# A change to a kernel

A Trainium2 kernel in Tile. Each change is traced through the code before it is run; then its result is given, and at the end why.

## The inputs

From the reference program:

~~~python
D_MODEL = 1024
BATCH = 1
SEQ = 256
DEPTH = 2
M_MLSTM = 512
MLSTM_HEADS = 4
MLSTM_HEAD_DIM = M_MLSTM // MLSTM_HEADS
CHUNK = 128
CONV_WIDTH = 5
FORGET_BIAS_LO = 3.0
FORGET_BIAS_HI = 6.0
M_FOURIER = 256
FOURIER_GROUPS = 4
FOURIER_GROUP_DIM = M_FOURIER // FOURIER_GROUPS
M_S5 = 256
S5_GROUP = 16
S5_GROUPS = M_S5 // S5_GROUP
S5_STATE = 64
DT_MIN = 1e-3
DT_MAX = 1e-1
N_BRANCHES = 3
D_FF = 4 * D_MODEL
EPS = 1e-6
OFF_Q = 0
OFF_K = OFF_Q + M_MLSTM
OFF_V = OFF_K + M_MLSTM
OFF_O = OFF_V + M_MLSTM
OFF_IG = OFF_O + M_MLSTM
OFF_FG = OFF_IG + 2 * MLSTM_HEADS
OFF_FOURIER = OFF_FG + 2 * MLSTM_HEADS
OFF_S5 = OFF_FOURIER + M_FOURIER
OFF_GATE = OFF_S5 + M_S5
N_IN = OFF_GATE + N_BRANCHES * D_MODEL
kernel_name = 'hybrid_mlstm_fnet_s5_encoder'
F32 = jnp.float32
~~~

The reference program's inputs, by name, type and shape:

~~~text
x: float32 [1, 256, 1024]
g_mix_pre: float32 [2, 1024]
g_mix_post: float32 [2, 1024]
g_ffn_pre: float32 [2, 1024]
g_ffn_post: float32 [2, 1024]
w_in: float32 [2, 1024, 5648]
b_in: float32 [2, 5648]
conv_w: float32 [2, 5, 1024]
conv_b: float32 [2, 1024]
mlstm_norm_g: float32 [2, 512]
w_up_mlstm: float32 [2, 512, 1024]
w_up_fourier: float32 [2, 256, 1024]
s5_lam_re: float32 [2, 2, 16, 64]
s5_lam_im: float32 [2, 2, 16, 64]
s5_log_dt: float32 [2, 2, 16]
s5_b_re: float32 [2, 2, 16, 64, 16]
s5_b_im: float32 [2, 2, 16, 64, 16]
s5_c_re: float32 [2, 2, 16, 16, 64]
s5_c_im: float32 [2, 2, 16, 16, 64]
s5_d: float32 [2, 16, 16]
w_glu: float32 [2, 256, 2048]
b_glu: float32 [2, 2048]
w_out: float32 [2, 1024, 1024]
w_ffn1: float32 [2, 1024, 4096]
w_ffn2: float32 [2, 4096, 1024]
~~~

## The kernel

This version passes the check below. Parts that the changes do not touch are left out, as marked.

~~~python
import math
from contextlib import ExitStack
import numpy as np
import concourse.bass as bass
import concourse.tile as tile
from concourse import mybir
from concourse._compat import with_exitstack
F32 = mybir.dt.float32
F32R = mybir.dt.float32r
AF = mybir.ActivationFunctionType
ALU = mybir.AluOpType
P = 128
D = 1024
S = 256
NT = S // P
DEPTH = 2
NK = D // P
NH = 4
DH = 128
M_ML = NH * DH
M_FO = 256
# ... lines 22 to 27 left out
D_FF = 4 * D
EPS = 1e-6
OFF_Q = 0
OFF_V = 2 * M_ML
OFF_O = OFF_V + M_ML
OFF_IG = OFF_O + M_ML
OFF_FG = OFF_IG + 2 * NH
OFF_FO = OFF_FG + 2 * NH
OFF_S5 = OFF_FO + M_FO
OFF_GATE = OFF_S5 + M_S5
N_IN = OFF_GATE + 3 * D
NIGF = OFF_S5 - OFF_IG
JN = S // 2
CW = 5
# ... lines 42 to 46 left out
INV_2PI = 1.0 / (2.0 * math.pi)
# ... lines 48 to 53 stand in the diff
C_M2 = C_JT + JN
# ... lines 55 to 57 left out
NCST = C_HP + 2
def shape_constants():
# ... lines 60 to 65 left out
    same = (p[:, None] // FO_DIM) == (p[None, :] // FO_DIM)
# ... lines 67 to 80 left out
    c[:, C_M8] = p < NH
    c[:, C_M8 + 1] = p >= NH
    c[:, C_HP] = math.pi / 2
# ... lines 84 to 90 stand in the diff
    ROFF[_n] = _o
# ... lines 92 to 94 left out
def encoder_kernel(ctx: ExitStack, tc: tile.TileContext, a: dict, out: bass.AP, dbg=None):
# ... lines 96 to 99 left out
    wp = ctx.enter_context(tc.tile_pool(name="wp", bufs=3))
    bp = ctx.enter_context(tc.tile_pool(name="bp", bufs=7))
    tp = ctx.enter_context(tc.tile_pool(name="tp", bufs=8))
    sp = ctx.enter_context(tc.tile_pool(name="sp", bufs=2))
    mmp = ctx.enter_context(tc.tile_pool(name="mmp", bufs=4, space=PSUM))
    accp = ctx.enter_context(tc.tile_pool(name="accp", bufs=4, space=PSUM))
    dp = ctx.enter_context(tc.tile_pool(name="dp", bufs=2, space=DRAM))
    uid = [0]
    def nm(s):
        uid[0] += 1
        return f"{s}_{uid[0]}"
    def mm_ps():
        return mmp.tile([P, 512], F32, tag="mm", name=nm("mm"))
    def acc_ps():
        return accp.tile([P, 512], F32, tag="acc", name=nm("acc"))
    def ring(shape, dt=F32):
        return bp.tile(shape, dt, tag="ring", name=nm("ring"))
    def t1k(shape=None, dt=F32):
        return tp.tile(shape or [P, S], dt, tag="t1k", name=nm("t1k"))
    def small(shape, tag, bufs=2):
        return sp.tile(shape, F32, tag=tag, name=nm(tag), bufs=bufs)
    def per(shape, name, dt=F32):
        return cp.tile(shape, dt, tag=name, name=name)
    act = nc.scalar.activation
    V = nc.vector
    G = nc.gpsimd
    stt = V.scalar_tensor_tensor
    mm = nc.tensor.matmul
    def dump(name, ap):
        if dbg is not None and name in dbg:
            nc.sync.dma_start(dbg[name], ap)
    x_sb = per([P, NT, D], "x_sb")
    xin = a["x"]
    for t in range(NT):
        nc.sync.dma_start(x_sb[:, t, :], xin[0, t * P:(t + 1) * P, :])
    cst = per([P, NCST], "cst")
    nc.scalar.dma_start(cst, a["cst"])
# ... lines 137 to 142 stand in the diff
    QT = per([P, 2, 2, 2, 2, P], "QT")
    Wt = per([P, 2, 2, 2 * NGP, 2, GC], "Wt")
    Kbd = per([P, 2, 2, 4, 32], "Kbd")
    tabC = per([P, 2 * NGP, JN], "tabC")
    tabS = per([P, 2 * NGP, JN], "tabS")
# ... lines 148 to 170 stand in the diff
            for c in range(2):
# ... lines 172 to 189 stand in the diff
        V.tensor_scalar(k, xin, 1.0 / math.log(2.0), MAGIC, ALU.mult, ALU.add)
        V.tensor_scalar(k, k, MAGIC, None, ALU.subtract)
        stt(r, k, -LN2_1, xin, ALU.mult, ALU.add)
# ... lines 193 to 201 left out
    def log1p_cols(o, e, shape, tag):
# ... lines 203 to 209 left out
        for n in (11, 9, 7, 5, 3):
# ... lines 211 to 251 stand in the diff
            nc.scalar.dma_start(rows[o:o + n, :], src)
        b = a["b_in"]
        put("s5b", b[l, OFF_S5:OFF_GATE].rearrange("(r c) -> r c", c=P))
        put("qkb", b[l, OFF_Q:OFF_V].rearrange("(r c) -> r c", c=P))
        put("ob", b[l, OFF_O:OFF_IG].rearrange("(r c) -> r c", c=P))
        put("gb", b[l, OFF_GATE:N_IN].rearrange("(r c) -> r c", c=P))
# ... lines 258 to 265 stand in the diff
        transpose(ps[:, :NROW], rows[:NROW, :], NROW)
        c = per([P, NROW], f"pc{l}")
        V.tensor_copy(c, ps[:, :NROW])
        ch = per([P, NROW], f"pch{l}")
        V.tensor_scalar(ch, c, 0.5, None, ALU.mult)
        pc.append(c)
        pch.append(ch)
    def col(l, name, i=0, n=1, half=False):
        t = pch[l] if half else pc[l]
        return t[:, ROFF[name] + i:ROFF[name] + i + n]
    def s5_rows():
# ... lines 277 to 287 left out
        nc.scalar.dma_start(lim, a["s5_lam_im"].rearrange("l d (gp g) p -> (l d gp) (g p)", g=2))
# ... lines 289 to 294 stand in the diff
        dtb = dt.unsqueeze(2).broadcast_to([R, 2, NST])
        V.tensor_tensor(b3(X), b3(lre), dtb, ALU.mult)
        V.tensor_tensor(b3(th), b3(lim), dtb, ALU.mult)
        tn = rt("tn")
        act(tn, X, AF.Tanh, scale=0.5)
# ... lines 300 to 303 left out
        stt(E, tn, 2.0, om, ALU.mult, ALU.mult)
# ... lines 305 to 310 stand in the diff
        stt(r, kk, -TWO_PI_3, r, ALU.mult, ALU.add)
        V.tensor_scalar(r, r, SIN_MAX, -SIN_MAX, ALU.min, ALU.max)
        s1 = rt("s1")
        sh = rt("sh")
        act(s1, r, AF.Sin)
        act(sh, r, AF.Sin, scale=0.5)
# ... lines 317 to 322 left out
        stt(lm1, cm1, 1.0, E, ALU.add, ALU.mult)
        V.tensor_add(lm1, lm1, cm1)
        V.tensor_scalar(stk[:, 2, :], lm1, 1.0, None, ALU.add)
# ... lines 326 to 331 stand in the diff
        V.tensor_mul(d2, lim, lim)
# ... lines 333 to 335 left out
        n2 = rt("n2")
# ... lines 337 to 342 left out
        V.tensor_sub(n1, n1, n2)
        V.tensor_mul(stk[:, 1, :], n1, den)
        ps = acc_ps()
# ... lines 346 to 351 stand in the diff
        wb = pcol(5).unsqueeze(2).broadcast_to([P, W16, JN])
        jb = cst[:, C_JT:C_JT + JN].unsqueeze(1).broadcast_to([P, W16, JN])
        G.tensor_tensor(tabC, wb, jb, ALU.mult)
        V.tensor_scalar(tabS, tabC, MAGIC, None, ALU.add)
        V.tensor_scalar(tabS, tabS, MAGIC, None, ALU.subtract)
        G.tensor_tensor(tabC, tabC, tabS, ALU.subtract)
# ... lines 358 to 363 stand in the diff
        tm = buf[:, 1536:2048].rearrange("p (r g c) -> p r g c", r=2, c=GC)
        for i, n in enumerate(("s5_b_re", "s5_b_im")):
            nc.sync.dma_start(braw[:, i], a[n][l].rearrange("d (gp g) p c -> (g p) (d gp) c", g=2))
        def cmul(ore, oim, ar, ai, br, bi, t1, t2, conj=False):
# ... lines 368 to 372 left out
            G.tensor_tensor(oim, t1, t2, ALU.subtract if conj else ALU.add)
        def bc(i):
# ... lines 375 to 380 stand in the diff
            for t in range(2):
# ... lines 382 to 409 stand in the diff
                    for g4 in range(4):
                        g = d * NGP + ct * 4 + g4
# ... lines 412 to 414 left out
        V.tensor_tensor(Kbd.rearrange("p d c g k -> p (d c) g k"),
                        kp[:, :P].rearrange("p (q k) -> p q k", k=32).unsqueeze(2).broadcast_to([P, 4, 4, 32]),
                        cst[:, C_M4:C_M4 + 4].unsqueeze(1).unsqueeze(3).broadcast_to([P, 4, 4, 32]), ALU.mult)
        for d in range(2):
# ... lines 419 to 431 stand in the diff
                    for tau in range(2):
# ... lines 433 to 439 stand in the diff
                            elif d == 0:
                                mm(bp4[g4][:, o + 1:o + JN], w, zsT[rows, ct, 1, 0:JN - 1], start=False, stop=True,
                                   skip_group_check=True)
# ... lines 443 to 475 stand in the diff
            for e in range(2):
                mm(yv[:, ct, e, :], Kbd[:, 1 - e, ct].rearrange("p g k -> p (g k)"), zsT[:, ct, e, :],
                   start=(ct == 0 and e == 0), stop=False, skip_group_check=True)
        for d in range(2):
            for ct in range(2):
                for e in range(2):
                    for r in range(2):
                        for g4 in range(4):
# ... lines 484 to 492 stand in the diff
            act(q, y, AF.Square)
# ... lines 494 to 497 left out
            stt(g, q, 1.0, y, ALU.add, ALU.mult)
            ej = lambda t: t.rearrange("p (e j) -> p e j", e=2)
# ... lines 500 to 550 stand in the diff
        act(ab, fgv, AF.Abs)
# ... lines 552 to 561 stand in the diff
        kw = dict(skip_group_check=True)
        mm(cps[:, 0:4], le, nl[:, 0, 0:4], start=True, stop=True, **kw)
# ... lines 564 to 570 left out
        r8 = small([P, NT, 8], "r8", 1)
# ... lines 572 to 577 left out
        M8 = sp.tile([8, S], F32, tag="M8", name=nm("M8"), bufs=1)
        Mf = sp.tile([8, S], F32, tag="Mf", name=nm("Mf"), bufs=1)
# ... lines 580 to 590 stand in the diff
        for t in range(NT):
            transpose(cps2[:, t * 8:t * 8 + 8], M8[:, t * P:(t + 1) * P], 8)
# ... lines 593 to 599 stand in the diff
                go = gi if t == d else Gx[d]
# ... lines 601 to 640 stand in the diff
            for jt in range(NT):
                mm(sps[jt][:, :S], qk[:, NH + h, jt * P:(jt + 1) * P], qk[:, h, :], start=True, stop=True)
            pt = {}
            for d in range(2):
                for jt in range(NT):
# ... lines 646 to 655 stand in the diff
                    js = [j for j in range(NT) if (j <= t if d == 0 else j >= t)]
                    for i, j in enumerate(js):
# ... lines 658 to 662 left out
                V.tensor_tensor(rd, rd, em[:, t].rearrange("p (d h) -> p d h", d=2)[:, :, h], ALU.max)
                V.reciprocal(rd, rd)
# ... lines 665 to 673 stand in the diff
        for t in range(NT):
            for h in range(NH):
# ... lines 676 to 692 stand in the diff
                transpose(ps[:, t * P:(t + 1) * P], hm[:, t, h, :])
            og = t1k()
# ... lines 695 to 706 stand in the diff
            hi, lo = wo[k]
# ... lines 708 to 727 stand in the diff
                        k == 0, k == 1)
                for i, pp in ((1, p2), (0, p1)):
                    for k in range(2):
                        o = i * 2 * P + c * P
                        mm3(pp[:, :S], gu[0][:, k, o:o + P], gu[1][:, k, o:o + P], yg[0][:, k, :], yg[1][:, k, :],
# ... lines 733 to 739 stand in the diff
                act(s2, p2[:, :S], AF.Tanh, scale=0.5, bias=col(l, "bg", 8 + n, half=True))
                z1 = t1k()
# ... lines 742 to 745 left out
                m_ = t1k()
                stt(m_, th3[0][:, n, :], 1.0, pm[:, :S], ALU.add, ALU.mult)
# ... lines 748 to 815 stand in the diff
def kernel(**inputs):
# ... lines 817 to 819 left out
    arrays, aps = {}, {}
    host = {n: np.ascontiguousarray(inputs[n]) for n in _INS}
    host["cst"] = shape_constants()
    for n, v in host.items():
# ... lines 824 to 830 stand in the diff
~~~

## The check

Each version is built for the chip and then run in the instruction-level simulator with its race detector on. The run must end, and the outputs must be finite and agree with the reference within bounds. A version can fail by a data race, a semaphore race, a deadlock, NaN or inf, wrong values, a read of memory that it has not written, or a refusal by the build. The simulator fills memory that was never written with NaN and refuses most reads of bytes that still belong to an earlier tile. Tile gives a tile its slot at its first write; tiles of one tag take their slots in the order in which the code first writes them, while other ready work may be reordered; a deadlock over slots is found when the kernel is built. The race detector takes semaphore waits and drains, with what follows from them, as order. Queue order serves between TensorE's matmuls and transposes, except in the row-tile case below; on another engine it does not order a compute instruction's write after an earlier compute instruction's read, whatever the distance. It also counts as data races, when nothing orders them, two engines on one PSUM bank and 32-partition quadrant, reads included; two matmuls from different row tiles of one tiling mode into one bank and quadrant; and two Pool instructions in which different Q7 cores both read or both write the same 16 partitions, the cores being counted from each operand's start partition. A wait on an engine's compute instruction covers its earlier compute instructions. Most reads of SBUF or PSUM bytes last written under another tensor's name are refused, padding included.

## Change 1, to the kernel above

~~~diff
--- before.py
+++ after.py
@@ -48,6 +48,7 @@
 MAGIC = 12582912.0
 SIN_MAX = 3.1415925
 SIN_TURN = 6.2831850
+ROOT_D = math.sqrt(D)
 GELU_C = math.sqrt(2.0 / math.pi)
 C_ID, C_LE, C_GE, C_CD, C_SD, C_CS = 0, 128, 256, 384, 512, 640
 C_JT = C_CS + 2 * 2 * S
@@ -84,7 +85,7 @@
     c[:, C_HP + 1] = -0.5
     return c.astype(np.float32)
 ROWS = [("s5b", 2), ("qkb", 8), ("ob", 4), ("gb", 24), ("cw", 40), ("cb", 8), ("ng", 4),
-        ("gm", 8), ("gf", 8), ("bg", 16), ("sd", 2)]
+        ("bg", 16), ("sd", 2)]
 ROFF = {}
 _o = 0
 for _n, _c in ROWS:
@@ -137,6 +138,7 @@
     ident = cst[:, C_ID:C_ID + P]
     ones = per([P, P], "ones")
     G.memset(ones, 1.0)
+    junk = per([P, 512], "junk", mybir.dt.bfloat16)
     hT = [per([P, NK, S], f"hT{i}", F32R) for i in range(2)]
     v_sb = per([P, NT, NH, DH + 1], "v_sb")
     G.memset(v_sb[:, :, :, DH:DH + 1], 1.0)
@@ -148,23 +150,37 @@
     par = per([P, 6, 32], "par")
     def transpose(o, i, k=P):
         nc.tensor.transpose(o, i, cst[:k, C_ID:C_ID + k])
-    def wunit(pieces, shape):
+    def wunit(pieces, shape, in_ring=False):
         raw = wp.tile(shape, F32, tag="raw", name=nm("raw"))
-        hi = wp.tile(shape, F32R, tag="whi", name=nm("whi"))
-        lo = wp.tile(shape, F32R, tag="wlo", name=nm("wlo"))
+        if in_ring:
+            both = ring([P, 2] + shape[1:], F32R)
+            hi, lo = both[:, 0], both[:, 1]
+        else:
+            hi = wp.tile(shape, F32R, tag="whi", name=nm("whi"))
+            lo = wp.tile(shape, F32R, tag="wlo", name=nm("wlo"))
         for dst, src in pieces:
             nc.sync.dma_start(dst(raw), src)
         act(hi, raw, AF.Copy)
         V.tensor_sub(lo, raw, hi.bitcast(F32))
         return hi, lo
-    def wcols(w, k0, kn, c0, cn):
+    def wcols(w, k0, kn, c0, cn, in_ring=False):
         return wunit([(lambda r: r, w[k0 * P:(k0 + kn) * P, c0:c0 + cn].rearrange("(k p) c -> p k c", p=P))],
-                     [P, kn, cn])
+                     [P, kn, cn], in_ring)
     def mm3(o, lhi, llo, rhi, rlo, start, stop):
         mm(o, lhi, rhi, start=start, stop=False)
         mm(o, lhi, rlo, start=False, stop=False)
         mm(o, llo, rhi, start=False, stop=stop)
-    def wstat_pair(w, c0, nk, ahi, alo, kper=4):
+    side = []
+    def tick(budget):
+        while side and budget > 0:
+            try:
+                budget -= next(side[0])
+            except StopIteration:
+                side.pop(0)
+    def flush():
+        while side:
+            tick(1e9)
+    def wstat_pair(w, c0, nk, ahi, alo, kper=4, budget=0.0):
         ps = [mm_ps() for _ in range(2)]
         for k0 in range(0, nk, kper):
             hi, lo = wcols(w, k0, kper, c0, 2 * P)
@@ -172,18 +188,57 @@
                 for k in range(kper):
                     mm3(ps[c][:, :S], hi[:, k, c * P:(c + 1) * P], lo[:, k, c * P:(c + 1) * P],
                         ahi[:, k0 + k, :], alo[:, k0 + k, :], k0 + k == 0, k0 + k == nk - 1)
+            tick(budget)
         return ps
-    def rstd_of(ss, n):
-        if n == 2:
-            s1 = small([P, 1], "rs1")
-            G.tensor_tensor(s1, ss[:, 0:1], ss[:, 1:2], ALU.add)
-        else:
-            s1 = ss[:, 0:1]
-        s2 = small([P, 1], "rs2")
-        G.tensor_scalar(s2, s1, 1.0 / D, EPS, ALU.mult, ALU.add)
-        s3 = small([P, 1], "rs3")
+    def rstd_of(ss):
+        s2 = small([P, 1], "rs2", 4)
+        G.tensor_scalar(s2, ss[:, 0:1], ss[:, 1:2], D * EPS, ALU.add, ALU.add)
+        s3 = small([P, 1], "rs3", 4)
         G.tensor_tensor(s3, s2, cst[:, C_HP + 1:C_HP + 2], ALU.pow)
         return s3
+    def half(c):
+        return slice(c * 512, (c + 1) * 512)
+    def w2k():
+        return sp.tile([P, 512], F32, tag="w2k", name=nm("w2k"), bufs=4)
+    def prenorm(t, g):
+        ss = small([P, 2], "ss", 4)
+        for c in range(2):
+            act(junk, x_sb[:, t, half(c)], AF.Square, accum_out=ss[:, c:c + 1])
+        rs = rstd_of(ss)
+        for c in range(2):
+            h = w2k()
+            stt(h, x_sb[:, t, half(c)], rs, g[:, half(c)], ALU.mult, ALU.mult)
+            ps = acc_ps()
+            for k in range(4):
+                transpose(ps[:, k * P:(k + 1) * P], h[:, k * P:(k + 1) * P])
+            o = [hT[i][:, c * 4:(c + 1) * 4, t * P:(t + 1) * P] for i in range(2)]
+            p3 = ps.rearrange("p (k q) -> p k q", k=4)
+            act(o[0], p3, AF.Copy, scale=ROOT_D)
+            stt(o[1], p3, ROOT_D, o[0].bitcast(F32), ALU.mult, ALU.subtract)
+    def postnorm(t, ps, g, store=False):
+        ss = small([P, 2], "ss", 4)
+        fg = []
+        for c in range(2):
+            act(junk, ps[c], AF.Square, accum_out=ss[:, c:c + 1])
+            f = w2k()
+            stt(f, ps[c], ROOT_D, g[:, half(c)], ALU.mult, ALU.mult)
+            fg.append(f)
+        rs = rstd_of(ss)
+        for c in range(2):
+            xv = x_sb[:, t, half(c)]
+            stt(xv, fg[c], rs, xv, ALU.mult, ALU.add)
+            if store:
+                nc.sync.dma_start(out[0, t * P:(t + 1) * P, half(c)], xv)
+    def load_gains(gpre, gpost):
+        gg = ring([P, 2, D])
+        for i, src in enumerate((gpre, gpost)):
+            if src is not None:
+                nc.sync.dma_start(gg[:, i, :], src.partition_broadcast(P))
+        return gg
+    def bcast_load(tag, src, n):
+        tl = sp.tile([P, n], F32, tag=tag, name=nm(tag), bufs=1)
+        nc.sync.dma_start(tl, src.partition_broadcast(P))
+        return tl
     def exp_cols(o, xin, shape, tag):
         k, r, p = (small(shape, f"{tag}{i}", 1) for i in range(3))
         ki = sp.tile(shape, mybir.dt.int32, tag=f"{tag}i", name=nm("ki"), bufs=1)
@@ -211,41 +266,9 @@
             stt(p, p, 1.0 / n, q, ALU.add, ALU.mult)
         V.tensor_scalar(p, p, 2.0, 2.0, ALU.mult, ALU.add)
         V.tensor_mul(o, p, s)
-    def prenorm(t, gcol):
-        ss = small([P, 2], "ss")
-        for c in range(2):
-            junk = sp.tile([P, 512], F32, tag="w2k", name=nm("junk"), bufs=3)
-            act(junk, x_sb[:, t, c * 512:(c + 1) * 512], AF.Square, accum_out=ss[:, c:c + 1])
-        rs = rstd_of(ss, 2)
-        for c in range(2):
-            h = sp.tile([P, 512], F32, tag="w2k", name=nm("hn"), bufs=3)
-            V.tensor_scalar(h, x_sb[:, t, c * 512:(c + 1) * 512], rs, None, ALU.mult)
-            ps = acc_ps()
-            for k in range(4):
-                transpose(ps[:, k * P:(k + 1) * P], h[:, k * P:(k + 1) * P])
-            for k in range(4):
-                kk = c * 4 + k
-                g = gcol[:, kk:kk + 1]
-                act(hT[0][:, kk, t * P:(t + 1) * P], ps[:, k * P:(k + 1) * P], AF.Copy, scale=g)
-                stt(hT[1][:, kk, t * P:(t + 1) * P], ps[:, k * P:(k + 1) * P], g,
-                    hT[0][:, kk, t * P:(t + 1) * P].bitcast(F32), ALU.mult, ALU.subtract)
-    def postnorm(t, ps, gbc):
-        ss = small([P, 2], "ss")
-        for c in range(2):
-            junk = sp.tile([P, 512], F32, tag="w2k", name=nm("junk"), bufs=3)
-            act(junk, ps[c], AF.Square, accum_out=ss[:, c:c + 1])
-        rs = rstd_of(ss, 2)
-        for c in range(2):
-            y = sp.tile([P, 512], F32, tag="w2k", name=nm("pn"), bufs=3)
-            stt(y, ps[c], rs, gbc[:, c * 512:(c + 1) * 512], ALU.mult, ALU.mult)
-            V.tensor_add(x_sb[:, t, c * 512:(c + 1) * 512], x_sb[:, t, c * 512:(c + 1) * 512], y)
-    def bcast_load(tag, src, n):
-        tl = sp.tile([P, n], F32, tag=tag, name=nm(tag), bufs=1)
-        nc.sync.dma_start(tl, src.partition_broadcast(P))
-        return tl
     pc, pch = [], []
     def load_columns(l):
-        rows = sp.tile([P, P], F32, tag="prow", name=nm("prow"), bufs=1)
+        rows = w2k()[:, 0:P]
         def put(name, src):
             o = ROFF[name]
             n = dict(ROWS)[name]
@@ -258,8 +281,6 @@
         put("cw", a["conv_w"][l].rearrange("w (r c) -> (w r) c", c=P))
         put("cb", a["conv_b"][l].rearrange("(r c) -> r c", c=P))
         put("ng", a["mlstm_norm_g"][l].rearrange("(r c) -> r c", c=P))
-        put("gm", a["g_mix_pre"][l].rearrange("(r c) -> r c", c=P))
-        put("gf", a["g_ffn_pre"][l].rearrange("(r c) -> r c", c=P))
         put("bg", a["b_glu"][l].rearrange("(r c) -> r c", c=P))
         put("sd", a["s5_d"][l].rearrange("g c -> (g c)").rearrange("(r c) -> r c", c=P))
         ps = acc_ps()
@@ -289,6 +310,7 @@
         nc.scalar.dma_start(ld, a["s5_log_dt"].rearrange("l d (gp g) -> (l d gp) g", g=2))
         dt = rt("dt", 2)
         exp_cols(dt, ld, [R, 2], "ex")
+        yield 3.0
         X = rt("X")
         th = rt("th")
         b3 = lambda t: t.rearrange("r (g p) -> r g p", g=2)
@@ -305,6 +327,7 @@
         kk = rt("kk")
         V.tensor_scalar(kk, th, INV_2PI, MAGIC, ALU.mult, ALU.add)
         V.tensor_scalar(kk, kk, MAGIC, None, ALU.subtract)
+        yield 1.0
         r = rt("r")
         stt(r, kk, -TWO_PI_1, th, ALU.mult, ALU.add)
         stt(r, kk, -TWO_PI_2, r, ALU.mult, ALU.add)
@@ -326,6 +349,7 @@
         V.tensor_mul(stk[:, 3, :], mag, s1)
         V.tensor_mul(stk[:, 4, :], mag, mag)
         V.tensor_scalar(stk[:, 5, :], r, INV_2PI, None, ALU.mult)
+        yield 1.5
         den = rt("den")
         d2 = rt("d2")
         V.tensor_mul(den, lre, lre)
@@ -346,6 +370,7 @@
         for i in range(6):
             transpose(ps[:, i * R:(i + 1) * R], stk[:, i, :], R)
         V.tensor_copy(par, ps[:, :6 * R])
+        yield 1.5
     def s5_tables(l):
         W16 = 2 * NGP
         pcol = lambda i: par[:, i, l * W16:(l + 1) * W16]
@@ -358,6 +383,7 @@
         act(tabS, tabC, AF.Sin, scale=SIN_TURN)
         act(tabC, tabC, AF.Abs)
         act(tabC, tabC, AF.Sin, scale=-SIN_TURN, bias=cst[:, C_HP:C_HP + 1])
+        yield 2.0
         buf = ring([P, 2048])
         braw = buf[:, 0:512].rearrange("p (r g c) -> p r g c", r=2, c=GC)
         bb = buf[:, 512:1536].rearrange("p (r t g c) -> p r t g c", r=2, t=2, c=GC)
@@ -375,6 +401,7 @@
             return pcol(i).unsqueeze(2).broadcast_to([P, W16, GC])
         cmul(bb[:, 0, 0], bb[:, 1, 0], bc(0), bc(1), braw[:, 0], braw[:, 1], tm[:, 0], tm[:, 1])
         cmul(bb[:, 0, 1], bb[:, 1, 1], bc(2), bc(3), bb[:, 0, 0], bb[:, 1, 0], tm[:, 0], tm[:, 1])
+        yield 0.5
         Qbd = ring([P, 2, 2, W16, 2, GC])
         m2 = cst[:, C_M2:C_M2 + 2].unsqueeze(1).unsqueeze(3).broadcast_to([P, W16, 2, GC])
         for r in range(2):
@@ -382,28 +409,31 @@
                 G.tensor_tensor(Qbd[:, r, t], bb[:, r, t].unsqueeze(2).broadcast_to([P, W16, 2, GC]), m2, ALU.mult)
         for r in range(2):
             for t in range(2):
-                ps = acc_ps()
+                ps = mm_ps()
                 for q in range(4):
                     transpose(ps[:, q * P:(q + 1) * P], Qbd[:, r, t, q * 4:(q + 1) * 4])
                 act(QT[:, r, t], ps, AF.Copy)
+        yield 0.5
         crow = ring([P, 2, 4, 2, NST])
         for i, n in enumerate(("s5_c_re", "s5_c_im")):
             src = a[n][l].rearrange("d g c p -> (d g c) p").rearrange("(q r) p -> r q p", r=P)
             for dup in range(2):
                 nc.sync.dma_start(crow[:, i, :, dup, :], src)
         for r in range(2):
-            ps = acc_ps()
+            ps = mm_ps()
             for q in range(4):
                 transpose(ps[:, q * P:(q + 1) * P], crow[:, r, q])
             mk = cst[:, C_M2 + 2 * r:C_M2 + 2 * r + 2].unsqueeze(1).unsqueeze(3).broadcast_to([P, W16, 2, GC])
             V.tensor_tensor(Wt[:, r, 0], ps.rearrange("p (g h c) -> p g h c", h=2, c=GC), mk, ALU.mult)
+        yield 1.0
         tw = ring([P, 2, W16, 32])
         f3 = lambda t: t.rearrange("p g h c -> p g (h c)")
         def bc32(i):
             return pcol(i).unsqueeze(2).broadcast_to([P, W16, 32])
         cmul(f3(Wt[:, 0, 1]), f3(Wt[:, 1, 1]), bc32(2), bc32(3), f3(Wt[:, 0, 0]), f3(Wt[:, 1, 0]),
              tw[:, 0], tw[:, 1], conj=True)
-        kp = acc_ps()
+        yield 0.5
+        kp = mm_ps()
         for d in range(2):
             for ct in range(2):
                 for r in range(2):
@@ -419,13 +449,13 @@
             for ct in range(2):
                 kv = Kbd[:, d, ct].rearrange("p g k -> p (g k)")
                 stt(kv, ident, col(l, "sd", ct), kv, ALU.mult, ALU.add)
-    def s5_branch(l, zsT):
-        t1 = ring([P, 4, 2, 2, JN])
-        t2 = ring([P, 4, 2, 2, JN])
-        Z = [ring([P, 4, 2, 2, JN]) for _ in range(2)]
+        yield 1.5
+    def s5_branch(l, zsT, yg, Z):
         for d in range(2):
             tc4 = tabC[:, d * NGP:(d + 1) * NGP].rearrange("p (c g) j -> p g c j", g=4)
             ts4 = tabS[:, d * NGP:(d + 1) * NGP].rearrange("p (c g) j -> p g c j", g=4)
+            rot = lambda t, g4: t[:, g4].unsqueeze(2).broadcast_to([P, 2, 2, JN])
+            v4 = lambda t: t.rearrange("p (c r j) -> p c r j", c=2, r=2)
             bp4 = [acc_ps() for _ in range(4)]
             for ct in range(2):
                 for r in range(2):
@@ -433,7 +463,7 @@
                         for g4 in range(4):
                             rows = slice(32 * g4, 32 * g4 + 32)
                             o = (ct * 2 + r) * JN
-                            w = QT[rows, r, tau, d * 2 + ct] if False else QT[rows, r, tau, d, ct, :]
+                            w = QT[rows, r, tau, d, ct, :]
                             if tau == 0:
                                 mm(bp4[g4][:, o:o + JN], w, zsT[rows, ct, d, :], start=True, stop=False,
                                    skip_group_check=True)
@@ -443,33 +473,33 @@
                             else:
                                 mm(bp4[g4][:, o:o + JN - 1], w, zsT[rows, ct, 0, 1:JN], start=False, stop=True,
                                    skip_group_check=True)
-            for g4 in range(4):
-                bv = bp4[g4].rearrange("p (c r j) -> p c r j", c=2, r=2)
-                cb = tc4[:, g4].unsqueeze(2).broadcast_to([P, 2, 2, JN])
-                sb = ts4[:, g4].unsqueeze(2).broadcast_to([P, 2, 2, JN])
-                V.tensor_tensor(t1[:, g4], bv, cb, ALU.mult)
-                V.tensor_tensor(t2[:, g4], bv, sb, ALU.mult)
-            part = lambda t, r: t[:, :, :, r, :].rearrange("p g c j -> p (g c) j")
+                    yield 0.3
             zz = Z[d]
             plus, minus = (ALU.add, ALU.subtract) if d == 0 else (ALU.subtract, ALU.add)
-            V.tensor_tensor(part(zz, 0), part(t1, 0), part(t2, 1), plus)
-            V.tensor_tensor(part(zz, 1), part(t1, 1), part(t2, 0), minus)
             for g4 in range(4):
+                zg = zz[:, g4]
+                t1, t2 = v4(w2k()), v4(w2k())
+                V.tensor_tensor(t1, v4(bp4[g4]), rot(tc4, g4), ALU.mult)
+                V.tensor_tensor(t2, v4(bp4[g4]), rot(ts4, g4), ALU.mult)
+                yield 1.2
+                V.tensor_tensor(zg[:, :, 0], t1[:, :, 0], t2[:, :, 1], plus)
+                V.tensor_tensor(zg[:, :, 1], t1[:, :, 1], t2[:, :, 0], minus)
                 for ct in range(2):
                     g = l * 2 * NGP + d * NGP + ct * 4 + g4
                     rho = par[:, 4, g:g + 1].broadcast_to([P, JN])
                     for r in range(2):
-                        zv = zz[:, g4, ct, r, :]
+                        zv = zg[:, ct, r, :]
                         if d == 1:
                             zv = zv[:, ::-1]
                         V.tensor_tensor_scan(zv, rho, zv, 0.0, ALU.mult, ALU.add)
-            for g4 in range(4):
-                cb = tc4[:, g4].unsqueeze(2).broadcast_to([P, 2, 2, JN])
-                sb = ts4[:, g4].unsqueeze(2).broadcast_to([P, 2, 2, JN])
-                V.tensor_tensor(t1[:, g4], zz[:, g4], cb, ALU.mult)
-                V.tensor_tensor(t2[:, g4], zz[:, g4], sb, ALU.mult)
-            V.tensor_tensor(part(zz, 0), part(t1, 0), part(t2, 1), minus)
-            V.tensor_tensor(part(zz, 1), part(t1, 1), part(t2, 0), plus)
+                yield 1.5
+                t1, t2 = v4(w2k()), v4(w2k())
+                V.tensor_tensor(t1, zg, rot(tc4, g4), ALU.mult)
+                V.tensor_tensor(t2, zg, rot(ts4, g4), ALU.mult)
+                yield 1.2
+                V.tensor_tensor(zg[:, :, 0], t1[:, :, 0], t2[:, :, 1], minus)
+                V.tensor_tensor(zg[:, :, 1], t1[:, :, 1], t2[:, :, 0], plus)
+                yield 0.7
         yp = acc_ps()
         yv = yp.rearrange("p (c e j) -> p c e j", c=2, e=2)
         for ct in range(2):
@@ -484,9 +514,7 @@
                             g = d * NGP + ct * 4 + g4
                             mm(yv[32 * g4:32 * g4 + 32, ct, e, :], Wt[:, r, e if d == 0 else 1 - e, g],
                                Z[d][:, g4, ct, r, :], start=False, stop=(d == 1 and r == 1), skip_group_check=True)
-        yg = [per([P, 2, S], f"yg{i}", F32R) if l == 0 else yg_t[i] for i in range(2)]
-        if l == 0:
-            yg_t.extend(yg)
+        yield 0.0
         for ct in range(2):
             y = yp[:, ct * S:(ct + 1) * S]
             q = t1k()
@@ -500,51 +528,8 @@
             tok = lambda t: t.rearrange("p (j e) -> p e j", e=2)
             act(tok(yg[0][:, ct]), ej(g), AF.Copy, scale=0.5)
             stt(tok(yg[1][:, ct]), ej(g), 0.5, tok(yg[0][:, ct]).bitcast(F32), ALU.mult, ALU.subtract)
-        return yg
-    yg_t = []
-    qk_scale = 0.25 * DH ** -0.5
-    def mixer(l):
-        w = a["w_in"][l]
-        hhi, hlo = hT
-        bc_igf = bcast_load("bcigf", a["b_in"][l, OFF_IG:OFF_S5], NIGF)
-        bc_v = bcast_load("bcv", a["b_in"][l, OFF_V:OFF_O], M_ML)
-        zf = per([P, NT, NIGF], "zf") if l == 0 else zf_t[0]
-        if l == 0:
-            zf_t.append(zf)
-        igf = [wcols(w, 4 * i, 4, OFF_IG, NIGF) if False else None for i in range(2)]
-        units = [wunit([(lambda r: r, w[k0 * P:(k0 + 3) * P if k0 < 6 else D, OFF_IG:OFF_S5]
-                         .rearrange("(k p) c -> p k c", p=P))], [P, min(3, NK - k0), NIGF]) for k0 in (0, 3, 6)]
-        for t in range(NT):
-            ps = mm_ps()
-            for k in range(NK):
-                hi, lo = units[k // 3]
-                mm3(ps[:, :NIGF], hhi[:, k, t * P:(t + 1) * P], hlo[:, k, t * P:(t + 1) * P],
-                    hi[:, k % 3, :], lo[:, k % 3, :], k == 0, k == NK - 1)
-            V.tensor_add(zf[:, t, :], ps[:, :NIGF], bc_igf)
-        zsT = per([P, 2, 2, JN], "zsT") if l == 0 else zs_t[0]
-        if l == 0:
-            zs_t.append(zsT)
-        ps = wstat_pair(w, OFF_S5, NK, hhi, hlo)
-        for c in range(2):
-            act(zsT[:, c].rearrange("p e j -> p j e"), ps[c][:, :S].rearrange("p (j e) -> p j e", e=2),
-                AF.Identity, bias=col(l, "s5b", c))
-        yg = s5_branch(l, zsT)
-        qk = ring([P, 8, S])
-        for c2 in range(4):
-            ps = wstat_pair(w, OFF_Q + c2 * 2 * P, NK, hhi, hlo)
-            for c in range(2):
-                i = c2 * 2 + c
-                z = t1k([P, S + CW - 1])
-                G.memset(z[:, 0:2], 0.0)
-                G.memset(z[:, S + 2:S + 4], 0.0)
-                act(z[:, 2:S + 2], ps[c][:, :S], AF.Identity, bias=col(l, "qkb", i))
-                u = t1k()
-                V.tensor_scalar(u, z[:, 0:S], col(l, "cw", i), col(l, "cb", i), ALU.mult, ALU.add)
-                for j in range(1, CW):
-                    stt(u, z[:, j:j + S], col(l, "cw", j * 8 + i), u, ALU.mult, ALU.add)
-                th = t1k()
-                act(th, u, AF.Tanh, scale=0.5)
-                stt(qk[:, i, :], th, 1.0, u, ALU.add, ALU.mult)
+            yield 1.2
+    def stabilisers(l, zf, st):
         fgv = zf[:, :, 2 * NH:4 * NH]
         igv = zf[:, :, 0:2 * NH]
         ab = small([P, NT, 8], "ab", 1)
@@ -552,10 +537,12 @@
         nab = small([P, NT, 8], "nab", 1)
         act(nab, ab, AF.Copy, scale=-1.0)
         exp_cols(ab, nab, [P, NT, 8], "ey")
+        yield 1.3
         log1p_cols(ab, ab, [P, NT, 8], "ey")
         nl = small([P, NT, 8], "nl", 1)
         V.tensor_scalar(nl, fgv, -1.0, 0.0, ALU.mult, ALU.max)
         V.tensor_add(nl, nl, ab)
+        yield 1.3
         cps = acc_ps()
         le = cst[:, C_LE:C_LE + P]
         ge = cst[:, C_GE:C_GE + P]
@@ -580,11 +567,12 @@
         zero8 = cst[0:8, C_M2 + 1:C_M2 + 2].broadcast_to([8, S])
         V.tensor_tensor_scan(Mf, zero8, R8, 0.0, ALU.add, ALU.max)
         V.tensor_tensor_scan(M8[:, ::-1], zero8, R8[:, ::-1], 0.0, ALU.add, ALU.max)
+        yield 1.0
         V.tensor_scalar(M8, M8, cst[0:8, C_M8 + 1:C_M8 + 2], None, ALU.mult)
         stt(M8, Mf, cst[0:8, C_M8:C_M8 + 1], M8, ALU.mult, ALU.add)
         md = dp.tile([8, S], F32, tag="md", name=nm("md"))
         nc.sync.dma_start(md, M8)
-        Gm = ring([P, 8, S])
+        Gm = st["Gm"]
         nc.sync.dma_start(Gm.rearrange("p r s -> p (r s)"),
                           md.rearrange("r s -> (r s)").partition_broadcast(P))
         cps2 = acc_ps()
@@ -593,7 +581,7 @@
         em = small([P, NT, 8], "em", 1)
         V.tensor_sub(em, cum, cps2[:, 0:16].rearrange("p (t c) -> p t c", t=NT))
         act(em, em, AF.Exp)
-        Gx = [sp.tile([P, NH, P], F32, tag="w2k", name=nm("gx"), bufs=3) for _ in range(2)]
+        Gx = [sp.tile([P, NH, P], F32, tag="gx", name=nm("gx"), bufs=2) for _ in range(2)]
         for d in range(2):
             for t in range(NT):
                 gi = Gm[:, d * NH:(d + 1) * NH, t * P:(t + 1) * P]
@@ -601,40 +589,37 @@
                 sg = 1 if d == 0 else -1
                 G.affine_select(go, gi, pattern=[[0, NH], [sg, P]], compare_op=ALU.is_ge, fill=1e30, base=0,
                                 channel_multiplier=-sg)
-        vps = [mm_ps() for _ in range(NT)]
-        for k0 in range(0, NK, 2):
-            hi, lo = wcols(w, k0, 2, OFF_V, M_ML)
-            for t in range(NT):
-                for k in range(2):
-                    mm3(vps[t], hhi[:, k0 + k, t * P:(t + 1) * P], hlo[:, k0 + k, t * P:(t + 1) * P],
-                        hi[:, k, :], lo[:, k, :], k0 + k == 0, k0 + k == NK - 1)
-        for t in range(NT):
-            V.tensor_tensor(v_sb[:, t, :, 0:DH], vps[t].rearrange("p (h c) -> p h c", h=NH),
-                            bc_v.rearrange("p (h c) -> p h c", h=NH), ALU.add)
-        fo_y = ring([P, 2, 2, S], F32R)
+        st.update(r8=r8, em=em, Gx=Gx)
+        yield 1.0
+    def fourier(zf, fo_y):
         for c in range(2):
             ps = acc_ps()
             for k in range(NT):
                 mm(ps, zf[:, k, 4 * NH + c * P:4 * NH + (c + 1) * P],
                    cst[:, C_CS + k * 2 * S:C_CS + (k + 1) * 2 * S], start=k == 0, stop=k == NT - 1)
-            pq = sp.tile([P, 2, S], F32, tag="w2k", name=nm("pq"), bufs=3)
+            pq = w2k()
             act(pq, ps, AF.Copy)
             ps2 = acc_ps()
-            mm(ps2[:, :S], cst[:, C_CD:C_CD + P], pq[:, 0], start=True, stop=False)
-            mm(ps2[:, :S], cst[:, C_SD:C_SD + P], pq[:, 1], start=False, stop=True)
+            mm(ps2[:, :S], cst[:, C_CD:C_CD + P], pq[:, 0:S], start=True, stop=False)
+            mm(ps2[:, :S], cst[:, C_SD:C_SD + P], pq[:, S:2 * S], start=False, stop=True)
             act(fo_y[:, 0, c, :], ps2[:, :S], AF.Copy)
             V.tensor_sub(fo_y[:, 1, c, :], ps2[:, :S], fo_y[:, 0, c, :].bitcast(F32))
-        oth = per([P, NH, S], "oth") if l == 0 else oth_t[0]
-        if l == 0:
-            oth_t.append(oth)
-        for c2 in range(2):
-            ps = wstat_pair(w, OFF_O + c2 * 2 * P, NK, hhi, hlo)
-            for c in range(2):
-                i = c2 * 2 + c
-                act(oth[:, i, :], ps[c][:, :S], AF.Tanh, scale=0.5, bias=col(l, "ob", i, half=True))
-        hm = per([P, NT, NH, DH], "hm") if l == 0 else hm_t[0]
-        if l == 0:
-            hm_t.append(hm)
+            yield 0.6
+    def conv_silu(l, qk, i):
+        z = qk[:, i, :]
+        u = t1k()
+        V.tensor_scalar(u, z, col(l, "cw", 2 * 8 + i), col(l, "cb", i), ALU.mult, ALU.add)
+        for j in (0, 1, 3, 4):
+            o = j - 2
+            lo_, hi_ = max(0, -o), S - max(0, o)
+            stt(u[:, lo_:hi_], z[:, lo_ + o:hi_ + o], col(l, "cw", j * 8 + i), u[:, lo_:hi_], ALU.mult, ALU.add)
+        yield 1.6
+        th = t1k()
+        act(th, u, AF.Tanh, scale=0.5)
+        stt(z, th, 1.0, u, ALU.add, ALU.mult)
+        yield 0.4
+    def cells(l, qk, st):
+        r8, em, Gm, Gx = (st[k] for k in ("r8", "em", "Gm", "Gx"))
         mv = small([P, NT * NH, 2], "mv", 1)
         for h in range(NH):
             sps = [acc_ps() for _ in range(NT)]
@@ -646,10 +631,10 @@
                     t0, t1_ = (jt * P, S) if d == 0 else (0, (jt + 1) * P)
                     e = t1k()
                     gsrc = Gm[:, d * NH + h, :] if t1_ - t0 == S else Gx[d][:, h, :]
-                    act(e[:, t0:t1_], gsrc, AF.Exp, scale=-1.0,
-                        bias=r8[:, jt, d * NH + h:d * NH + h + 1])
+                    act(e[:, t0:t1_], gsrc, AF.Exp, scale=-1.0, bias=r8[:, jt, d * NH + h:d * NH + h + 1])
                     stt(e[:, t0:t1_], sps[jt][:, t0:t1_], qk_scale, e[:, t0:t1_], ALU.mult, ALU.mult)
                     pt[d, jt] = e
+            yield 1.2
             for t in range(NT):
                 nps = acc_ps()
                 for d in range(2):
@@ -665,9 +650,10 @@
                 tmp = t1k([P, DH])
                 act(tmp, nps[:, 0:DH], AF.Copy, scale=rd[:, 0:1])
                 stt(hm[:, t, h, :], nps[:, 256:256 + DH], rd[:, 1:2], tmp, ALU.mult, ALU.add)
-                st = small([P, 6], "bst", 4)
-                V.bn_stats(st, hm[:, t, h, :])
-                V.bn_aggr(mv[:, t * NH + h, :], st)
+                bs = small([P, 6], "bst", 4)
+                V.bn_stats(bs, hm[:, t, h, :])
+                V.bn_aggr(mv[:, t * NH + h, :], bs)
+                yield 0.8
         rsd = small([P, NT * NH], "rsd", 1)
         G.tensor_scalar(rsd, mv[:, :, 1], 1.0, EPS, ALU.mult, ALU.add)
         G.tensor_tensor(rsd, rsd, cst[:, C_HP + 1:C_HP + 2].broadcast_to([P, NT * NH]), ALU.pow)
@@ -676,17 +662,8 @@
                 i = t * NH + h
                 V.tensor_scalar(hm[:, t, h, :], hm[:, t, h, :], mv[:, i, 0:1], rsd[:, i:i + 1],
                                 ALU.subtract, ALU.mult)
-        th3 = []
-        for g in range(3):
-            tg = ring([P, NK, S])
-            for c2 in range(4):
-                ps = wstat_pair(w, OFF_GATE + g * D + c2 * 2 * P, NK, hhi, hlo)
-                for c in range(2):
-                    i = c2 * 2 + c
-                    act(tg[:, i, :], ps[c][:, :S], AF.Tanh, scale=0.5, bias=col(l, "gb", g * 8 + i, half=True))
-            th3.append(tg)
-        ym = ring([P, 2, NH, S], F32R)
-        ymr = [ym[:, 0], ym[:, 1]]
+            yield 0.6
+    def cell_out(l, ym):
         for h in range(NH):
             ps = acc_ps()
             for t in range(NT):
@@ -695,12 +672,83 @@
             V.tensor_scalar(og, oth[:, h, :], 1.0, col(l, "ng", h, half=True), ALU.add, ALU.mult)
             y = t1k()
             V.tensor_tensor(y, ps[:, :S], og, ALU.mult)
-            act(ymr[0][:, h, :], y, AF.Copy)
-            V.tensor_sub(ymr[1][:, h, :], y, ymr[0][:, h, :].bitcast(F32))
+            act(ym[:, 0, h, :], y, AF.Copy)
+            V.tensor_sub(ym[:, 1, h, :], y, ym[:, 0, h, :].bitcast(F32))
+            yield 0.9
+    qk_scale = 0.25 * DH ** -0.5
+    zf = per([P, NT, NIGF], "zf")
+    zsT = per([P, 2, 2, JN], "zsT")
+    yg = [per([P, 2, S], f"yg{i}", F32R) for i in range(2)]
+    oth = per([P, NH, S], "oth")
+    hm = per([P, NT, NH, DH], "hm")
+    hhi, hlo = hT
+    def mixer(l):
+        w = a["w_in"][l]
+        B = MIX_TICK
+        bc_igf = bcast_load("bcigf", a["b_in"][l, OFF_IG:OFF_S5], NIGF)
+        bc_v = w2k()
+        nc.sync.dma_start(bc_v, a["b_in"][l, OFF_V:OFF_O].partition_broadcast(P))
+        iu = [wunit([(lambda r: r, w[k0 * P:min(k0 + 3, NK) * P, OFF_IG:OFF_S5].rearrange("(k p) c -> p k c", p=P))],
+                    [P, min(3, NK - k0), NIGF]) for k0 in (0, 3, 6)]
+        vu = [wcols(w, k0, 2, OFF_V, M_ML, in_ring=True) for k0 in range(0, NK, 2)]
+        for t in range(NT):
+            tt = slice(t * P, (t + 1) * P)
+            ps = mm_ps()
+            for k in range(NK):
+                hi, lo = iu[k // 3]
+                mm3(ps[:, :NIGF], hhi[:, k, tt], hlo[:, k, tt], hi[:, k % 3, :], lo[:, k % 3, :], k == 0, k == NK - 1)
+            V.tensor_add(zf[:, t, :], ps[:, :NIGF], bc_igf)
+            ps = mm_ps()
+            for k in range(NK):
+                hi, lo = vu[k // 2]
+                mm3(ps, hhi[:, k, tt], hlo[:, k, tt], hi[:, k % 2, :], lo[:, k % 2, :], k == 0, k == NK - 1)
+            V.tensor_tensor(v_sb[:, t, :, 0:DH], ps.rearrange("p (h c) -> p h c", h=NH),
+                            bc_v.rearrange("p (h c) -> p h c", h=NH), ALU.add)
+        ps = wstat_pair(w, OFF_S5, NK, hhi, hlo)
+        for c in range(2):
+            act(zsT[:, c].rearrange("p e j -> p j e"), ps[c][:, :S].rearrange("p (j e) -> p j e", e=2),
+                AF.Identity, bias=col(l, "s5b", c))
+        if l == 0:
+            for _ in s5_rows():
+                pass
+            for _ in s5_tables(0):
+                pass
+        Z = [ring([P, 4, 2, 2, JN]) for _ in range(2)]
+        qk = ring([P, 8, S])
+        st = {"Gm": ring([P, 8, S])}
+        fo_y = ring([P, 2, 2, S], F32R)
+        side.append(stabilisers(l, zf, st))
+        side.append(fourier(zf, fo_y))
+        for c2 in range(4):
+            ps = wstat_pair(w, OFF_Q + c2 * 2 * P, NK, hhi, hlo, budget=B)
+            for c in range(2):
+                i = c2 * 2 + c
+                act(qk[:, i, :], ps[c][:, :S], AF.Identity, bias=col(l, "qkb", i))
+                side.append(conv_silu(l, qk, i))
+        side.append(s5_branch(l, zsT, yg, Z))
+        side.append(cells(l, qk, st))
+        for c2 in range(2):
+            ps = wstat_pair(w, OFF_O + c2 * 2 * P, NK, hhi, hlo, budget=B)
+            for c in range(2):
+                i = c2 * 2 + c
+                act(oth[:, i, :], ps[c][:, :S], AF.Tanh, scale=0.5, bias=col(l, "ob", i, half=True))
+        th3 = []
+        for g in range(3):
+            tg = ring([P, NK, S])
+            if g == 2:
+                ym = ring([P, 2, NH, S], F32R)
+                side.append(cell_out(l, ym))
+            for c2 in range(4):
+                ps = wstat_pair(w, OFF_GATE + g * D + c2 * 2 * P, NK, hhi, hlo, budget=B)
+                for c in range(2):
+                    i = c2 * 2 + c
+                    act(tg[:, i, :], ps[c][:, :S], AF.Tanh, scale=0.5, bias=col(l, "gb", g * 8 + i, half=True))
+            th3.append(tg)
+        flush()
         mix = [ring([P, NK, S], F32R) for _ in range(2)]
         aps = [[acc_ps() for _ in range(2)] for _ in range(NT)]
         wm, wf, wg = a["w_up_mlstm"][l], a["w_up_fourier"][l], a["w_glu"][l]
-        gbc = bcast_load("gpost", a["g_mix_post"][l], D)
+        wo = {}
         def outproj(k, tlist):
             if k not in wo:
                 wo[k] = wcols(a["w_out"][l], k, 1, 0, D)
@@ -708,20 +756,19 @@
             for t in tlist:
                 for c in range(2):
                     mm3(aps[t][c], mix[0][:, k, t * P:(t + 1) * P], mix[1][:, k, t * P:(t + 1) * P],
-                        hi[:, 0, c * 512:(c + 1) * 512], lo[:, 0, c * 512:(c + 1) * 512], k == 0, k == NK - 1)
-        wo = {}
+                        hi[:, 0, half(c)], lo[:, 0, half(c)], k == 0, k == NK - 1)
         fu = None
         for n2 in range(4):
-            mu = wcols(wm, 0, 4, n2 * 2 * P, 2 * P)
+            c0 = n2 * 2 * P
             if n2 % 2 == 0:
-                fu = wcols(wf, 0, 2, n2 * 2 * P, 4 * P)
-            c0 = n2 * 2 * P
+                fu = wcols(wf, 0, 2, c0, 4 * P)
             gu = wunit([(lambda r: r[:, :, 0:2 * P], wg[:, c0:c0 + 2 * P].rearrange("(k p) c -> p k c", p=P)),
                         (lambda r: r[:, :, 2 * P:4 * P], wg[:, D + c0:D + c0 + 2 * P].rearrange("(k p) c -> p k c", p=P))],
                        [P, 2, 4 * P])
+            mu = wcols(wm, 0, 4, c0, 2 * P)
             for c in range(2):
                 n = n2 * 2 + c
-                pf, pm, p1, p2 = mm_ps(), mm_ps(), mm_ps(), mm_ps()
+                pf, p2, p1, pm = mm_ps(), mm_ps(), mm_ps(), mm_ps()
                 for k in range(2):
                     o = ((n2 % 2) * 2 + c) * P
                     mm3(pf[:, :S], fu[0][:, k, o:o + P], fu[1][:, k, o:o + P], fo_y[:, 0, k, :], fo_y[:, 1, k, :],
@@ -733,7 +780,7 @@
                             k == 0, k == 1)
                 for k in range(NH):
                     mm3(pm[:, :S], mu[0][:, k, c * P:(c + 1) * P], mu[1][:, k, c * P:(c + 1) * P],
-                        ymr[0][:, k, :], ymr[1][:, k, :], k == 0, k == NH - 1)
+                        ym[:, 0, k, :], ym[:, 1, k, :], k == 0, k == NH - 1)
                 acc = t1k()
                 stt(acc, th3[1][:, n, :], 1.0, pf[:, :S], ALU.add, ALU.mult)
                 s2 = t1k()
@@ -748,68 +795,91 @@
                 V.tensor_add(acc, acc, m_)
                 act(mix[0][:, n, :], acc, AF.Copy, scale=0.5)
                 stt(mix[1][:, n, :], acc, 0.5, mix[0][:, n, :].bitcast(F32), ALU.mult, ALU.subtract)
-                if n >= 2:
+                if 2 <= n < NK - 1:
                     outproj(n - 2, range(NT))
+        gg = load_gains(a["g_ffn_pre"][l], a["g_mix_post"][l])
         for t in range(NT):
-            for k in (NK - 2, NK - 1):
+            for k in range(NK - 3, NK):
                 outproj(k, [t])
+            postnorm(t, aps[t], gg[:, 1])
+            prenorm(t, gg[:, 0])
+    def ffn(l):
+        w1, w2 = a["w_ffn1"][l], a["w_ffn2"][l]
+        last = l + 1 == DEPTH
+        NF = D_FF // P
+        hid, wf2 = {}, {}
+        def split(hd, i, src, ts):
+            act(hd[:, 0, i, ts], src, AF.Copy)
+            V.tensor_sub(hd[:, 1, i, ts], src, hd[:, 0, i, ts].bitcast(F32))
+        fu = [wcols(w1, k0, 2, 0, 4 * P, in_ring=True) for k0 in range(0, NK, 2)]
+        hd0 = ring([P, 2, 4, S], F32R)
         for t in range(NT):
-            postnorm(t, aps[t], gbc)
-    zf_t, zs_t, oth_t, hm_t = [], [], [], []
-    def ffn(l):
-        hhi, hlo = hT
-        w1, w2 = a["w_ffn1"][l], a["w_ffn2"][l]
-        gbc = bcast_load("gpost", a["g_ffn_post"][l], D)
+            tt = slice(t * P, (t + 1) * P)
+            ps = mm_ps()
+            for k in range(NK):
+                hi, lo = fu[k // 2]
+                mm3(ps, hhi[:, k, tt], hlo[:, k, tt], hi[:, k % 2, :], lo[:, k % 2, :], k == 0, k == NK - 1)
+            r = w2k()
+            act(r, ps, AF.Relu)
+            V.tensor_tensor(r, r, r, ALU.mult)
+            pt = mm_ps()
+            for i in range(4):
+                transpose(pt[:, i * P:(i + 1) * P], r[:, i * P:(i + 1) * P])
+            split(hd0, slice(0, 4), pt.rearrange("p (k q) -> p k q", k=4), tt)
+        for i in range(4):
+            hid[i] = (hd0, i)
         aps = [[acc_ps() for _ in range(2)] for _ in range(NT)]
-        NCH = D_FF // (2 * P)
-        hid = {}
         def f1(c):
-            ps = wstat_pair(w1, c * 2 * P, NK, hhi, hlo)
+            ps = wstat_pair(w1, c * 2 * P, NK, hhi, hlo, budget=FFN_TICK)
             hd = ring([P, 2, 2, S], F32R)
-            hr = [hd[:, i] for i in range(2)]
             for i in range(2):
                 r = t1k()
                 act(r, ps[i][:, :S], AF.Relu)
                 q = t1k()
                 V.tensor_tensor(q, r, r, ALU.mult)
-                act(hr[0][:, i, :], q, AF.Copy)
-                V.tensor_sub(hr[1][:, i, :], q, hr[0][:, i, :].bitcast(F32))
-            hid[c] = hr
-        def f2(c, tlist):
-            for k in range(2):
-                kk = c * 2 + k
-                if kk not in wf2:
-                    wf2[kk] = wcols(w2, kk, 1, 0, D)
-                hi, lo = wf2[kk]
-                for t in tlist:
-                    for n in range(2):
-                        mm3(aps[t][n], hid[c][0][:, k, t * P:(t + 1) * P], hid[c][1][:, k, t * P:(t + 1) * P],
-                            hi[:, 0, n * 512:(n + 1) * 512], lo[:, 0, n * 512:(n + 1) * 512],
-                            kk == 0, kk == 2 * NCH - 1)
-        wf2 = {}
-        f1(0)
-        for c in range(1, NCH):
+                split(hd, i, q, slice(0, S))
+                hid[c * 2 + i] = (hd, i)
+        def f2(kk, tlist):
+            if kk not in wf2:
+                wf2[kk] = wcols(w2, kk, 1, 0, D)
+            hi, lo = wf2[kk]
+            hd, i = hid[kk]
+            for t in tlist:
+                tt = slice(t * P, (t + 1) * P)
+                for n in range(2):
+                    mm3(aps[t][n], hd[:, 0, i, tt], hd[:, 1, i, tt], hi[:, 0, half(n)], lo[:, 0, half(n)],
+                        kk == 0, kk == NF - 1)
+        todo = 0
+        for c in range(2, NF // 2):
             f1(c)
-            f2(c - 1, range(NT))
+            while todo < 2 * c - 1 and todo < NF - 3:
+                f2(todo, range(NT))
+                todo += 1
+                if todo % 2 == 0 and todo >= 4 and c < NF // 2 - 1:
+                    break
+        while todo < NF - 3:
+            f2(todo, range(NT))
+            todo += 1
+        flush()
+        gg = load_gains(None if last else a["g_mix_pre"][l + 1], a["g_ffn_post"][l])
         for t in range(NT):
-            f2(NCH - 1, [t])
-        for t in range(NT):
-            postnorm(t, aps[t], gbc)
-    load_columns(0)
-    s5_rows()
-    s5_tables(0)
-    load_columns(1)
+            for kk in range(NF - 3, NF):
+                f2(kk, [t])
+            postnorm(t, aps[t], gg[:, 1], store=last)
+            if not last:
+                prenorm(t, gg[:, 0])
+    gg = load_gains(a["g_mix_pre"][0], None)
+    for t in range(NT):
+        prenorm(t, gg[:, 0])
     for l in range(DEPTH):
-        for t in range(NT):
-            prenorm(t, col(l, "gm", 0, 8))
+        load_columns(l)
+    for l in range(DEPTH):
         mixer(l)
-        for t in range(NT):
-            prenorm(t, col(l, "gf", 0, 8))
         if l + 1 < DEPTH:
-            s5_tables(l + 1)
+            side.append(s5_tables(l + 1))
         ffn(l)
-    for t in range(NT):
-        nc.sync.dma_start(out[0, t * P:(t + 1) * P, :], x_sb[:, t, :])
+MIX_TICK = 1.9
+FFN_TICK = 0.5
 _INS = ['x', 'g_mix_pre', 'g_mix_post', 'g_ffn_pre', 'g_ffn_post', 'w_in', 'b_in', 'conv_w', 'conv_b',
         'mlstm_norm_g', 'w_up_mlstm', 'w_up_fourier', 's5_lam_re', 's5_lam_im', 's5_log_dt', 's5_b_re', 's5_b_im',
         's5_c_re', 's5_c_im', 's5_d', 'w_glu', 'b_glu', 'w_out', 'w_ffn1', 'w_ffn2']
@@ -824,7 +894,7 @@
         arrays[f"in_{n}_dram"] = v
         aps[n] = nc.dram_tensor(f"in_{n}_dram", v.shape, mybir.dt.from_np(v.dtype), kind="ExternalInput").ap()
     out = nc.dram_tensor("out_0_dram", (1, S, D), F32, kind="ExternalOutput").ap()
-    with tile.TileContext(nc) as tc:
+    with tile.TileContext(nc, schedule_with_timeline_sim=True) as tc:
         encoder_kernel(tc, aps, out)
     r = _run(nc, [arrays], core_ids=[0])
     return r.results[0]["out_0_dram"]
~~~

### Trace

1. Hunks, in order.
 - Constants: `ROOT_D` is new; `gm`/`gf` leave `ROWS`, so NROW = 2+8+4+24+40+8+4+16+2 = 108.
 - `junk`: bf16 [P,512], new. `wunit`/`wcols`: optional `in_ring`, hi/lo as halves of one `ring` tile.
 - `side`/`tick`/`flush`: generators interleaved at trace time. `wstat_pair` ticks per k0.
 - `rstd_of`, `prenorm`, `postnorm`, `load_gains`: new scaling, gain rows broadcast in `ring`, `w2k` with 4 slots.
 - `load_columns`: `rows` comes from `w2k`.
 - `s5_rows`/`s5_tables`: generators; PSUM of the tables moves from `acc` to `mm`.
 - `s5_branch`: per-g4 work, `t1`/`t2` from `w2k`.
 - `mixer`: split into `stabilisers`, `fourier`, `conv_silu`, `cells`, `cell_out`; new ring order.
 - `ffn`: first 512 hidden columns token-major and transposed; three last `f2` per t; store in `postnorm`. Builder option `schedule_with_timeline_sim=True`.

2. Normalisation values. `G.tensor_scalar(s2, ss[:, 0:1], ss[:, 1:2], D * EPS, ALU.add, ALU.add)` gives Σx²+D·EPS; its power −0.5 equals the old rstd divided by √D. In `prenorm`, h = x·rs·g and both evacuations multiply by `ROOT_D`. In `postnorm`, f = ps·√D·g, then `stt(xv, fg[c], rs, xv, ALU.mult, ALU.add)`. Both agree with the old formulas. GpSimd touches only SBUF here. `junk` is bf16, but the sum goes to F32 `ss`; the Trainium skill's ScalarE tables page says the accumulator adds the fp32 results, so the narrow output does not enter the sum. `junk` is never read.

3. Unwritten halves? `load_gains(x, None)` writes only `gg[:,0]`, and the first prenorms read only `gg[:, 0]`. With `last`, only `gg[:,1]` is written and only `gg[:, 1]` is read. `rows` receives all 108 rows of 128 columns before `rows[:NROW, :]` is read. No NaN source there.

4. Convolution edges. `z` has no padding now. For j=0, o=−2: u[2:256] += z[0:254]; for j=4: u[0:254] += z[2:256]; j=2 initialises all of u with the bias. This is the old zero padding. `stt(z, th, 1.0, u, ...)` overwrites the row only after its reads, and `cells` follows all eight conv generators in `side`.

5. S5 rotation. `zg[:, :, 0]` = t1 part 0 plus/minus t2 part 1, as `part(zz,0)` had it; the second pair reads `zg` into t1/t2 before writing it. `rot` gives [P,2,1,JN] broadcast to [P,2,2,JN]. The row tiles of `mm(bp4[g4]...)` still have one bank per g4, so no two row tiles share a bank there.

6. The ring has 7 slots, and the mixer needs Z0, Z1, qk, Gm, fo_y, tg0, tg1, tg2, ym, mix0, mix1. Could tg2 be written before Z1, leaving Z1 without a slot? The ticks settle it; each has budget 1.9, with two per pair.
 - T1: 1.3+1.3. T2: 1.0+1.0 (stabilisers end; Gm written). T3: fourier 0.6+0.6, conv0 1.6. T4: 0.4+1.6, and so on; T10 is conv7's 1.6.
 - T11: 0.4, four times 0.3, then 1.2. T12: 1.5+1.2. T13: 0.7+1.2. Each g4 takes two ticks through T18.
 - T19: 0.7 and d=1's 0.3s. T20 reaches the first write of `Z[1]`.
 - g3 of d=1 ends at T27; T28 runs `yp` and both output steps.
 Q uses T1–T8, O T9–T12, gate 0 T13–T20, gate 1 T21–T28. tg1 is first written after T22 and tg2 after T30. Z1 therefore comes before tg1, and both Z have had their last reads traced before tg2. Rounding at an exactly spent budget moves a step by one tick, which does not reach T30.

7. Continuing the ring: tg2 takes one Z slot and ym the other; qk and Gm end with `cells`, before `flush()` returns and mix0/mix1 are written. That makes exactly 7 live: fo_y, three tg, ym, two mix. `gg = load_gains(...)` stands after the n loop, so fo_y, ym and th3 have no later reads. That closes the eighth request.

8. `ffn` ring: four `fu` and hd0 make 5. `f1(2)` needs no fu any more. Running `todo`: c=2 gives 3, c=3 gives 4, c=4 gives 6, c=14 gives 26, c=15 gives 29. During `f1(c)` for a middle c, hd c−2, c−1 and c live, 3 slots; `s5_tables` adds at most two at once (buf with Qbd, then crow, then tw). At the end hd14, hd15 and gg live. No cycle appears.

9. PSUM pools. `side` runs only its first generator, so bp4 (4 `acc` banks) does not stand beside another generator's banks. In `ffn`, `aps` holds all four `acc` banks while `s5_tables` ticks, and its `ps`/`kp` are now `mm_ps()`: a pair plus one, at most 3 of 4 in code order. `prenorm(t=0)` after `postnorm(t=0)` takes the banks freed by `aps[0]`.

10. Weight slots (`whi`, 3). At `iu` three are held, and `vu` uses only `raw` and ring. In the n loop fu, gu and mu fill three when `outproj(0)` asks for a fourth at n=2. Is it a cycle? n=3 needs no `wo`; its reads finish as other ready work and release gu1/mu1/fu0, and wo0 precedes wo1 in first-write order. At the tail, outproj 5, 6, 7 and f2 29, 30, 31 each hold exactly three.

11. FFN first block: ps [tok,512], relu, square, four transposes into `pt`, then `split` to hd0[:, :, 0:4, tt]. Features 0..511 map to kk 0..3; f1 starts at c=2, column 512. Complete and once each. hd0 is 2·4·256·4 = 8192 bytes, as large as `buf`.

12. `w2k` (4 slots of 2 KiB): postnorm holds two, prenorm two, `bc_v` one early, s5 two per half step. Space: gpost −4 KiB, bcv −2, prow −0.5; w2k +2, gx +4, junk +1. By these terms alone the growth is about 0.5 KiB; small tiles and the total are not counted here.

13. `s5_rows` now runs after zsT with `acc` free; `rt` and `stk` allocation are in left-out lines. `store=True` sends xv after its `stt`, ordered through the tile. hT rewrites in `prenorm` follow the gates or the last f1 through tracked reads.

14. No step ended in a failure. The riskiest new access is the first write of `Z[1]` against tg2 in the seven-slot ring; T20 against T30 closes it. The residual doubts are the unseen `rt` allocations and the new scheduling option. The forecast is that the version passes.

Verdict before the run: it passes the check (chance of passing: 77 in 100).

### Result

The version passed the check.

## Why change 1 passed

A near version deadlocked:

~~~text
DeadlockException: Deadlock detected!
Tile acc_579_3387 (needed by I-3388, InstMatmult from kernel.py::152) is waiting for a slot of tag 'acc' of pool 'accp' (bufs=4); all of that tag's slots are held by acc_546_3195, acc_547_3196, acc_548_3197, acc_549_3198.
Tile whi_673_3961 (needed by I-3964, InstActivation from kernel.py::163) is waiting for a slot of tag 'whi' of pool 'wp' (bufs=3); all of that tag's slots are held by whi_651_3832, whi_654_3850, whi_670_3943.
[cut]
~~~

From that version to this one:

~~~diff
--- before.py
+++ after.py
@@ -410,5 +410,5 @@
         for r in range(2):
             for t in range(2):
-                ps = acc_ps()
+                ps = mm_ps()
                 for q in range(4):
                     transpose(ps[:, q * P:(q + 1) * P], Qbd[:, r, t, q * 4:(q + 1) * 4])
@@ -421,5 +421,5 @@
                 nc.sync.dma_start(crow[:, i, :, dup, :], src)
         for r in range(2):
-            ps = acc_ps()
+            ps = mm_ps()
             for q in range(4):
                 transpose(ps[:, q * P:(q + 1) * P], crow[:, r, q])
@@ -434,5 +434,5 @@
              tw[:, 0], tw[:, 1], conj=True)
         yield 0.5
-        kp = acc_ps()
+        kp = mm_ps()
         for d in range(2):
             for ct in range(2):
~~~

The easiest place to break is the table work for layer 1, which `side.append(s5_tables(l + 1))` traces inside `ffn`. There `aps = [[acc_ps() for _ in range(2)] for _ in range(NT)]` takes all four slots of `accp` (`bufs=4`) and keeps them until `postnorm`, after the last `f2`.

The near version differs only in using `acc_ps()` for the tiles of the two transpose loops and `kp`. Its message shows a transpose destination, acc_579_3387, waiting while acc_546_3195 to acc_549_3198 hold every slot; these four are likely `aps`. By the code the cycle likely closes through the ring: `tw` is filled from `Wt`, whose `ps` tiles come after the blocked tile in the same tag (counted by names, acc_579 is the first of the `Qbd` transposes); ring tiles are first written in code order, so later `hd` tiles wait, their `f2` never run, and `aps` is never released. The whi_673_3961 wait is likely a consequence.

With `ps = mm_ps()` and `kp = mm_ps()` the tables use the other pool, where a `wstat_pair` holds two of four slots only until its evacuation. The deciding rule comes from the code, the stated slot order and the message: a tile interleaved into a long accumulation must not wait on that accumulation's own tag while the accumulators hold every slot of it and cannot be released until work that itself waits for that tile, by data or by slot order, has run. Before the change `s5_tables(l + 1)` ran ahead of `ffn(l)`, so `acc_ps()` was safe there.

On a chip. No chip run of this version is shown, and a pass in the simulator leaves that open.

The trace in hindsight. The forecast was right. Step 9 decided it: `aps` holds all four `acc` banks while the tables tick, and "its `ps`/`kp` are now `mm_ps()`". Recounted: `Z[1]` is first written at T20, tg2 only after T30; `todo` runs 3, 4, 6 and 26 to 29; the mixer tail holds seven ring tiles. Step 13 rested on left-out `rt` lines and step 14 left the scheduling option open; the result settles both for this build and this check, as well as step 10's weight-slot order. Step 9 did not spell out the ring path by which a blocked table tile would stop `f2`.

To carry over. When a helper's code is moved into the trace of a long accumulation, check which pool tag each of its tiles takes: if the accumulators hold every slot of that tag until work that itself waits for the helper's tiles, by data or by slot order, the build deadlocks.
